# A change to a kernel

A Trainium2 kernel in Tile. Each change is traced through the code before it is run; then its result is given, and at the end why.

## The inputs

From the reference program:

~~~python
D_MODEL = 1024
BATCH = 1
SEQ = 512
DEPTH = 2
DEC_BATCH = 8
DEC_SEQ = 4
PAST_LEN = 512
PAGE_SIZE = 128
N_MIXERS = 2
N_ATTN_LAYERS = (DEPTH + 1) // 2
N_RET_LAYERS = DEPTH // 2
ATT_HEADS = 8
ATT_KV_HEADS = 2
ATT_HEAD_DIM = D_MODEL // ATT_HEADS
ATT_GROUP = ATT_HEADS // ATT_KV_HEADS
IDX_HEADS = 4
IDX_DIM = 64
TOPK_MAX = 256
Q_BLOCK = 128
ATT_SPLITS = (ATT_HEADS * ATT_HEAD_DIM, ATT_KV_HEADS * ATT_HEAD_DIM, ATT_KV_HEADS * ATT_HEAD_DIM,
              IDX_HEADS * IDX_DIM, IDX_DIM, IDX_HEADS)
ATT_IN_DIM = sum(ATT_SPLITS)
NUM_BUCKETS = 32
MAX_DISTANCE = 128
RET_HEADS = D_MODEL // 256
RET_KEY_DIM = D_MODEL // RET_HEADS
RET_VAL_DIM = 2 * RET_KEY_DIM
RET_CHUNK = 128
RET_IN_DIM = 2 * RET_HEADS * RET_KEY_DIM + 2 * RET_HEADS * RET_VAL_DIM
D_FF = 4 * D_MODEL
EPS = 1e-6
kernel_name = "dsa_retention_hybrid_step"
F32 = jnp.float32
_drawn_inputs = setup_inputs
def setup_inputs(seed: int = 0) -> dict:
    key = jax.random.key(seed)
    ks = jax.random.split(key, 20)
    n_pages = PAST_LEN // PAGE_SIZE
    n_used = DEC_BATCH * n_pages
    n_phys = n_used + n_used // 4
    nrm = lambda kk, shape, s: jax.random.normal(kk, shape, F32) * s
    page_table = jax.random.permutation(ks[0], n_phys)[:n_used].reshape(DEC_BATCH, n_pages).astype(jnp.int32)
    return {
        "x_prompt": nrm(ks[1], (BATCH, SEQ, D_MODEL), 1.0),
        "x_sample": nrm(ks[2], (DEC_BATCH, DEC_SEQ, D_MODEL), 1.0),
        "cache_k": nrm(ks[3], (N_ATTN_LAYERS, n_phys, PAGE_SIZE, ATT_KV_HEADS, ATT_HEAD_DIM), 1.0),
        "cache_v": nrm(ks[4], (N_ATTN_LAYERS, n_phys, PAGE_SIZE, ATT_KV_HEADS, ATT_HEAD_DIM), 1.0),
        "cache_kidx": nrm(ks[5], (N_ATTN_LAYERS, n_phys, PAGE_SIZE, IDX_DIM), 1.0),
        "state_ret": nrm(ks[6], (N_RET_LAYERS, DEC_BATCH, RET_HEADS, RET_KEY_DIM, RET_VAL_DIM), 0.1),
        "page_table": page_table,
        "rel_bias": nrm(ks[7], (NUM_BUCKETS, ATT_HEADS), 0.3),
        "ln_mix": 1.0 + nrm(ks[8], (DEPTH, D_MODEL), 0.01),
        "ln_mlp": 1.0 + nrm(ks[9], (DEPTH, D_MODEL), 0.01),
        "att_w_in": nrm(ks[10], (N_ATTN_LAYERS, D_MODEL, ATT_IN_DIM), D_MODEL ** -0.5),
        "att_q_gain": 1.0 + nrm(ks[11], (N_ATTN_LAYERS, ATT_HEAD_DIM), 0.01),
        "att_k_gain": 1.0 + nrm(ks[12], (N_ATTN_LAYERS, ATT_HEAD_DIM), 0.01),
        "att_w_out": nrm(ks[13], (N_ATTN_LAYERS, ATT_HEADS * ATT_HEAD_DIM, D_MODEL), (ATT_HEADS * ATT_HEAD_DIM) ** -0.5),
        "ret_w_in": nrm(ks[14], (N_RET_LAYERS, D_MODEL, RET_IN_DIM), D_MODEL ** -0.5),
        "ret_w_out": nrm(ks[15], (N_RET_LAYERS, RET_HEADS * RET_VAL_DIM, D_MODEL), (RET_HEADS * RET_VAL_DIM) ** -0.5),
        "mlp_w_in": nrm(ks[16], (DEPTH, D_MODEL, D_FF), D_MODEL ** -0.5),
        "mlp_w_out": nrm(ks[17], (DEPTH, D_FF, D_MODEL), D_FF ** -0.5),
    }
def setup_inputs(seed=0):
    import zlib
    import numpy as np
    out = dict(_drawn_inputs(seed))
    spreads = {}
    factors = {'ln_mlp': 4.383, 'att_q_gain': 8.0, 'att_k_gain': 6.089}
    for name, (base, spread) in spreads.items():
        noise = np.random.default_rng([zlib.crc32(name.encode()), seed]).standard_normal(out[name].shape)
        drawn = base * np.exp(spread * noise) if base else spread * noise
        out[name] = __import__('jax').numpy.asarray(drawn.astype(out[name].dtype))
    for name, factor in factors.items():
        out[name] = (out[name] * factor).astype(out[name].dtype)
    return out
~~~

## The kernel

This version passes the check below. Parts that the changes do not touch are left out, as marked.

~~~python
import math
from contextlib import ExitStack, contextmanager
import numpy as np
import concourse.bass as bass
import concourse.tile as tile
from concourse import mybir
from concourse._compat import with_exitstack
from concourse.masks import make_identity
import concourse._compat as _compat
def _warn_once_fixed(msg, *args, **kwargs):
    kwargs.pop("level", None)
_compat.warn_once_per_call_stack = _warn_once_fixed
# ... lines 13 to 18 left out
FT = mybir.dt.float32
# ... lines 20 to 23 left out
OP = mybir.AluOpType
# ... lines 25 to 29 left out
NS = NB * TS
T = SP + NS
# ... lines 32 to 120 left out
def decoder_step(ctx, tc, x_prompt, x_sample, cache_k, cache_v, cache_kidx, state_ret, page_table,
# ... lines 122 to 126 left out
    V, A, G, PE, SY = nc.vector, nc.scalar, nc.gpsimd, nc.tensor, nc.sync
    base = ctx.enter_context(tc.tile_pool(name="base", bufs=1))
    wp = ctx.enter_context(tc.tile_pool(name="wp", bufs=2))
    tmp = ctx.enter_context(tc.tile_pool(name="tmp", bufs=2))
    dram = ctx.enter_context(tc.tile_pool(name="dram", bufs=1, space=bass.MemoryType.DRAM))
    PS = {}
    psum = ctx.enter_context(tc.tile_pool(name="psum", bufs=2, space=bass.MemoryType.PSUM))
    def ps_mm():
        return psum.tile([128, 2, 512], FT, name="mm", tag="mm")
    def ps_a():
        return psum.tile([128, 512], FT, name="pa", tag="pa")
    def ps_b():
        return psum.tile([128, 512], FT, name="pb", tag="pb")
# ... lines 140 to 152 left out
    def open_operands(first, hs):
        if first:
            xc = ctx.enter_context(tc.tile_pool(name="xc", bufs=28, side="right"))
            PS["xs"] = (xc, "xs", 28)
        st = ExitStack()
        PS["fast"] = st.enter_context(tc.tile_pool(name="fast", bufs=1, side="right"))
        PS["hs"] = hs
        return st
    def halves(ps, rows=slice(0, 128)):
        return ps[rows, :, :HALF] if len(ps.shape) == 3 else two(ps[rows])
    def two(ap):
        return ap.rearrange("p (c n) -> p c n", c=2)
# ... lines 165 to 175 left out
    follow, side, held = [], [], []
# ... lines 177 to 184 left out
    def finish(evac, i, ps):
        g = evac(i, ps)
        if g is not None:
            next(g)
            follow.append(g)
# ... lines 190 to 198 left out
    def tick():
        more()
        release()
        for s in side:
# ... lines 203 to 207 left out
    def drain(first, other=(), share=1.0):
        spent = since = 0.0
        while first:
            gens = other if other and spent > 0 else first
            try:
                t = next(gens[0])
                spent += t if gens is first else -t / share
# ... lines 215 to 221 left out
    xsp = inputs.enter_context(tc.tile_pool(name="xsp", bufs=16, side="right"))
# ... lines 223 to 231 left out
    for c in range(4):
        xin.append([hs_tile(FT)[:, :512].rearrange("p (b d) -> p b d", b=2) for _ in range(2)])
# ... lines 234 to 236 left out
        if c % 2 == 0:
            xin_s.append(hs_tile(FT)[:NS, :512])
            SY.dma_start(xin_s[-1], x_sample[:, :, 256 * c:256 * (c + 2)].rearrange("b t d -> (b t) d"))
    ident = base.tile([128, 128], FT, name="ident")
    make_identity(nc, ident)
    ones = base.tile([128, 128], FT, name="ones")
    G.memset(ones, 1.0)
    warm = base.tile([1, 1], FT, name="warm")
    A.activation(warm, ones[:1, :1], AF.Square)
    xT = [base.tile([128, T], FT, name=f"x{k}") for k in range(KT)]
    XS = [None] * KT
    acc = base.tile([128, TP], FT, name="acc")
    G.memset(acc, 0.0)
    gains = base.tile([128, 34], FT, name="gains")
    RB = base.tile([128, T], FT, name="RB")
    v1 = base.tile([128, 8], FT, name="v1")
    cr = base.tile([128, NCR], FT, name="cr")
    ca = ap.tile([128, NCA - NCR], FT, name="ca")
    ptab = base.tile([1, NB * NPG], I32, name="ptab")
    def cst(name, rows=128):
        lo, hi = _CA[name]
        return cr[:rows, lo:hi] if hi <= NCR else ca[:rows, lo - NCR:hi - NCR]
    def rsqrt(x, w):
        y, a = w
        V.tensor_scalar(y.bitcast(I32), x.bitcast(I32), 1, None, op0=OP.logical_shift_right)
        V.tensor_scalar(y.bitcast(I32), y.bitcast(I32), -1.0, 1597463007.0, op0=OP.mult, op1=OP.add)
        for _ in range(3):
            V.tensor_tensor(a, y, y, op=OP.mult)
# ... lines 265 to 272 stand in the diff
        for i, src in enumerate(srcs):
            for j in range(4):
                PE.matmul(ps[32 * j:32 * (j + 1), :QT], ones[:, :32], src[:, QT * j:QT * (j + 1)],
                          start=(i == 0), stop=(i == len(srcs) - 1), skip_group_check=True, tile_position=(0, 32 * j))
        w = tmp.tile([128, T], FT, name="rw", tag="sq").rearrange("p (i n) -> p i n", i=4)
        V.tensor_scalar(w[:, 0], ps[:, :QT], 1.0 / n, EPS, op0=OP.mult, op1=OP.add)
        return rsqrt(w[:, 0], (w[:, 1], w[:, 2]))
    def spread_rows(r, dst):
        pp = ps_a(), ps_b()
        for j in range(4):
            PE.matmul(pp[j // 2][:, QT * (j % 2):QT * (j % 2 + 1)], ident[:, 32 * j:32 * j + 1].to_broadcast([128, 128]), r,
                      start=True, stop=True)
        A.activation(dst[:, :HALF], pp[0][:, :HALF], AF.Copy)
        V.tensor_copy(dst[:, HALF:], pp[1][:, :HALF])
    def token_sums(src):
        ps = ps_b()
        for b in range(5):
            PE.matmul(ps[:, b:b + 1], src[:, 128 * b:128 * (b + 1)], ones[:, 0:1], start=True, stop=True)
        return ps
    def spread(r):
        pa, pb = ps_a(), ps_b()
        for b in range(4):
            PE.matmul(pa[:, 128 * b:128 * (b + 1)], r[:, b:b + 1].to_broadcast([128, 128]), ident, start=True, stop=True)
# ... lines 296 to 311 stand in the diff
        else:
            spread_rows(r, RB)
        norm["pending"] = False
# ... lines 315 to 321 stand in the diff
        xh, xl = XS[k] = (xs_tile(), xs_tile())
        g = gains[:, gi * 8 + k:gi * 8 + k + 1]
        A.activation(xh, xT[k], AF.Identity, scale=g)
        V.scalar_tensor_tensor(xl, xT[k], g, xh.bitcast(FT), op0=OP.mult, op1=OP.subtract)
        square_x(k, KT if gi == 0 else KT - 2)
    late = []
    def square_x(k, n=KT - 2):
        sq = tmp.tile([128, T], FT, name="sq")
        A.activation(sq, xT[k], AF.Square)
        if k >= n:
            late.append(sq)
        elif k == 0:
            G.tensor_copy(acc[:, :T], sq)
        else:
            G.tensor_tensor(acc[:, :T], sq, acc[:, :T], op=OP.add)
    XC = [{} for _ in range(KT // 2)]
    XP = [None] * KT
    def take_pair(k, gi):
        g = gains[:, gi * 8 + k:gi * 8 + k + 1]
        lo, hi = slice(0, HALF), slice(HALF, T)
        def split(h, l, x):
            A.activation(h, x, AF.Identity, scale=g)
            V.scalar_tensor_tensor(l, x, g, h.bitcast(FT), op0=OP.mult, op1=OP.subtract)
        if k % 2 == 0:
            a, b = xs_tile(), hs_tile()
# ... lines 347 to 355 left out
    def combine(i, gi):
        lo, hi = slice(0, HALF), slice(HALF, T)
        x0, x1 = hs_tile(FT), hs_tile(FT)
        for k, x in ((2 * i, x0), (2 * i + 1, x1)):
            A.activation(x, xT[k], AF.Identity, scale=gains[:, gi * 8 + k:gi * 8 + k + 1])
# ... lines 361 to 367 left out
        for src, names in ((t, ("t3", "t4")), (n, ("n1", "n2"))):
            h, l = xs_tile(), xs_tile()
            split_into(h, l, src)
            XC[i].update({names[0]: (h[:, lo], l[:, lo]), names[1]: (h[:, hi], l[:, hi])})
            yield 0.8
    def split_w(view, eng):
# ... lines 374 to 378 left out
        A.activation(h, view, AF.Copy)
        eng.tensor_tensor(l, view, h.bitcast(FT), op=OP.subtract)
        return h, l
    def block(src, k0, nk, c0, cols, xs, evac, m=128, eng=None):
        raw = {}
        def view():
            if "v" not in raw:
                t = raw_tile()
                raw["v"] = t[:, :nk * cols].rearrange("p (k c) -> p k c", k=nk)
                SY.dma_start(raw["v"], src[128 * k0:128 * (k0 + nk), c0:c0 + cols]
# ... lines 389 to 391 left out
        def unit(u):
            got = {}
            def split():
                got["w"] = split_w(view()[:, :, m * per * u:m * per * (u + 1)], eng or V)
                yield nk * per * m / 128 * 0.75
            def parts():
                xx = xs() if callable(xs) else xs
                for t in range(per):
                    yield from tile_of(got["w"], xx, t, m, evac, per * u + t)
            return dict(load=view, split=split, parts=parts, rest=lambda: [])
        return [unit(u) for u in range(cols // (m * per))]
    def tile_of(hl, xs, t, m, evac, i):
        ps = ps_mm()
        n = len(xs)
        for k in range(n):
            xh, xl = xs[k]
            for w, xx in ((hl[0], (xh, xl)), (hl[1], (xh,))):
                for x in xx:
                    for c in range(2):
                        PE.matmul(ps[:m, c, :HALF], w[:, k, m * t:m * (t + 1)],
                                  x[c] if isinstance(x, tuple) else x[:, HALF * c:HALF * (c + 1)],
                                  start=(k == 0 and w is hl[0] and x is xh),
                                  stop=(k == n - 1 and w is hl[1]))
            if k % 2:
# ... lines 416 to 422 stand in the diff
                yield 1.5
    def fast_block(src, c0, evac):
        got, W = {}, {}
        def view():
            if "v" not in got:
                got["v"] = raw_tile().rearrange("p (k c) -> p k c", k=8)
                SY.dma_start(got["v"], src[:, c0:c0 + 256].rearrange("(k p) c -> p k c", p=128))
            return got["v"]
        def split():
            fp = PS["fast"]
            v = view().rearrange("p (i j) (f c) -> p i j f c", j=2, f=2)
            a11, a21, a12, a22 = (v[:, :, j, f, :] for j in range(2) for f in range(2))
            def part(name, a):
                W[name] = [fp.tile([128, 4, 128], FR, name=n, tag=n, bufs=b) for n, b in (("sh", 6), ("sl", 5))]
                split_into(*W[name], a)
            def add(a, b):
                t = fp.tile([128, 4, 128], FT, name="ss", tag="ss", bufs=3)
                V.tensor_tensor(t, a, b, op=OP.add)
                return t
            part("a11", a11)
            yield 1.5
            part("s3", add(a11, a21))
            yield 1.5
            s1 = add(a21, a22)
# ... lines 447 to 457 left out
        def product(ps, w, x, first=False):
# ... lines 459 to 464 left out
        lo, hi = slice(0, HALF), slice(HALF, T)
        def parts():
            ps = got["ps"] = ps_mm()
# ... lines 468 to 470 left out
            A.activation(r0[:, lo], P, AF.Copy)
            yield 1.5
            product(N, "s3", "t3", True)
            A.activation(r1[:, hi], N, AF.Copy, scale=-1.0)
            yield 1.5
            product(P, "s2", "n2")
            A.activation(r1[:, lo], P, AF.Copy, scale=-1.0)
            yield 1.5
            Q = ps_a()[:, :HALF]
# ... lines 480 to 497 left out
    def run(units):
        ahead, after = [], []
        lead = 0.0
        todo = iter(range(len(units)))
        def prepare():
            nonlocal lead
            while lead < 9.0:
                if not ahead:
                    i = next(todo, None)
                    if i is None:
                        return
                    for u in units[i:i + 3]:
                        u["load"]()
                    ahead.append(units[i]["split"]())
                try:
                    lead += next(ahead[0])
                except StopIteration:
                    ahead.pop(0)
        for u in units:
            u.get("before", int)()
            prepare()
            for n, t in enumerate(u["parts"]()):
                lead -= t
                tick()
                if n % 2 and after:
                    after.pop(0)()
                    lead -= 1.5
                    tick()
                prepare()
            after += u["rest"]()
        for f in after:
            f()
            tick()
    def dense8(src, c0, cols, evac, m=128, eng=None):
        return block(src, 0, 8, c0, cols, XS, evac, m, eng)
    def dense4(src, k0, xs, evac, eng=None):
        return block(src, k0, 4, 0, 512, xs, evac, eng=eng) + \
            block(src, k0, 4, 512, 512, xs, lambda m, ps: evac(m + 4, ps), eng=eng)
    def add_to_x(done=None):
        def evac(m, ps):
            V.tensor_tensor(two(xT[m]), halves(ps), two(xT[m]), op=OP.add)
            if done:
                return done(m)
        return evac
    def split_into(dst_h, dst_l, src):
        A.activation(dst_h, src, AF.Copy)
        V.tensor_tensor(dst_l, src, dst_h.bitcast(FT), op=OP.subtract)
    if True:
        w_in = att_w_in[0]
        pg = ps_a()
        PE.transpose(pg[:, :34], grow, ident[:34, :34])
        V.tensor_copy(gains, pg[:, :34])
        for k in range(KT):
            ps = ps_mm()
            for b in range(4):
                src = xin[k // 2][b // 2][:, b % 2, 128 * (k % 2):128 * (k % 2 + 1)]
                PE.transpose(ps[:, 0, 128 * b:128 * (b + 1)], src, ident)
            PE.transpose(ps[:, 1, :NS], xin_s[k // 4][:, 128 * (k % 4):128 * (k % 4 + 1)], ident[:NS, :NS])
            V.tensor_copy(xT[k][:, :SP], ps[:, 0, :])
            V.tensor_copy(xT[k][:, SP:], ps[:, 1, :NS])
            take_x(k, 0)
# ... lines 559 to 565 stand in the diff
            rb = ap.tile([32, HEADS], FT, name="rb")
            SY.dma_start(rb, rel_bias)
            for c, (lo, hi) in enumerate(((0, 512), (512, NBK))):
                n = hi - lo
                oh = ap.tile([128, 1280], FT, name="oh", tag="P", bufs=3)[:32, :1024].rearrange("p (a n) -> p a n", a=2)
                SY.dma_start(oh[:, :, :n], c_bkt[:, :, lo:hi])
                yield 0.1
                pbk = ps_a()
                PE.matmul(pbk[:8, :n], rb, oh[:, 0, :n], start=True, stop=True)
                brow = ap.tile([8, 512], FT, name="brow", tag="KT", bufs=5)
                V.tensor_tensor(brow[:, :n], pbk[:8, :n], oh[:8, 1, :n], op=OP.add)
                SY.dma_start(brow_s[:, lo:hi], brow[:, :n])
                yield 0.5
        def repeat_bias():
            SY.dma_start(brow_d, brow_s[:, None, :].to_broadcast([HEADS, 128, NBK]))
            yield 0.1
        qiT = [hs_tile(FT) for _ in range(2)]
        kw = hs_tile(FT)[:68]
        kiT = hs_tile(FT)
        kitok = ap.tile([128, 5, 68], FT, name="kitok")
        SC, ready = {}, set()
        nmask = ap.tile([128, 1152], BF, name="nmask")
        qis = ap.tile([128, 2, 4, 32], FT, name="qis")
        G.memset(qis, 0.0)
# ... lines 590 to 595 stand in the diff
                PE.matmul(pq[:, :NS], cst("seldup")[r], qiT[i][r, SP:], start=True, stop=True)
                hi = 2 * i + s
                V.tensor_copy(qis[:, :, :, 4 * hi:4 * hi + 4],
                              pq[:, :NS].rearrange("p (g j t) -> p g j t", g=2, j=4))
        def ev_kw(i, ps):
            V.tensor_tensor(two(kw), halves(ps, slice(0, 68)), two(RB[:68]), op=OP.mult)
            yield
            for c, (lo, hi) in enumerate(((0, 512), (512, T))):
                ps = ps_a()
                PE.matmul(ps[:, :hi - lo], cst("seldup", 64), kw[:64, lo:hi], start=True, stop=True)
                A.activation(kiT[:, lo:hi], ps[:, :hi - lo], AF.Copy)
            ps = ps_b()
            for b in range(5):
                n = 128 if b < 4 else NS
                PE.transpose(ps[:n, 68 * b:68 * (b + 1)], kw[:, 128 * b:128 * b + n], ident[:68, :68])
            A.activation(kitok[:, :4, :], ps[:, :272].rearrange("p (b d) -> p b d", b=4), AF.Copy)
# ... lines 612 to 620 stand in the diff
            for hi in range(4):
                r0 = 64 * (hi % 2)
                ps = ps_a()
                PE.matmul(ps[:, :W], qiT[hi // 2][r0:r0 + 64, 128 * blk:128 * (blk + 1)],
                          kiT[r0:r0 + 64, :W], start=True, stop=True)
                rl = ap.tile([128, 1280], FT, name="rl", tag="P", bufs=3)[:, :W]
                A.activation(rl, ps[:, :W], AF.Relu)
                wi = kitok[:, blk, 64 + hi:65 + hi]
                if hi == 0:
                    V.tensor_scalar(sc, rl, wi, None, op0=OP.mult)
                else:
                    V.scalar_tensor_tensor(sc, rl, wi, sc, op0=OP.mult, op1=OP.add)
                yield W / 600
            V.tensor_tensor(sc[:, W - 128:], sc[:, W - 128:], cst("upto"), op=OP.min)
            ready.add(blk)
        def select(blk):
            m8 = ap.tile([128, 8], FT, name=f"m8{blk}")
            W = 128 * (blk + 1)
            while blk not in ready:
                yield 0.5
            sc = SC[blk]
            for _ in range(TOPK // 8):
                with background():
                    V.max(out=m8, in_=sc)
                    V.match_replace(out=sc, in_to_replace=m8, in_values=sc, imm_value=TAKEN)
                yield W / 480
            o = BLK_OFF[blk] - 128
# ... lines 648 to 655 left out
        def load_kidx():
            kid["t"] = raw_tile().rearrange("p (b n d) -> p b n d", b=NB, n=NPG)
            for j in range(NB * NPG):
                r = SY.value_load(ptab[0:1, j:j + 1], min_val=0, max_val=cache_k.shape[1] - 1)
                pages.append(r)
# ... lines 661 to 664 left out
        def sample_scores():
            while len(ready) < 3:
                yield 0.5
            for gr in range(2):
                ps = ps_b()
                PE.matmul(ps[:, :4], ei[:, gr, :], kitok[:NS, 4, 64:68], start=True, stop=True)
                wj = tmp.tile([128, 4], FT, name="wj")
                wc = tmp.tile([128, 1], FT, name="wc")
# ... lines 673 to 677 left out
            for gr in range(2):
                kis = []
                for j in range(4):
# ... lines 681 to 685 left out
                    if j % 2 == 0:
                        kis.append(hs_tile(FT)[:, :512].rearrange("p (i n) -> p i n", i=2))
                    A.activation(kis[-1][:, j % 2, :], ps[:, :256], AF.Copy)
                    yield 0.2
                pi = ps_mm()
                for n in range(NPG):
                    r = slice(64 * (n % 2), 64 * (n % 2) + 64)
# ... lines 693 to 702 left out
                rls.append(rl)
                yield 1.0
            pscore = ps_mm()
# ... lines 706 to 720 left out
            for _ in range(TOPK_S // 8):
                with background():
                    V.max(out=s8, in_=ss[:, :T])
                    V.match_replace(out=ss[:, :T], in_to_replace=s8, in_values=ss[:, :T], imm_value=TAKEN)
                yield 1.3
            V.max(out=s8, in_=ss[:, :T])
            V.memset(s8[:, TOPK_S % 8:], DUMMY)
            V.match_replace(out=ss, in_to_replace=s8, in_values=ss, imm_value=TAKEN)
            V.tensor_scalar(nsel, ss[:, :T], PRESENT, None, op0=OP.is_gt)
            yield 1.6
        kT = [ap.tile([128, T], FT, name=f"kT{g}") for g in range(KVH)]
        ve = ap.tile([128, 5], FT, name="ve")
        vtok = ap.tile([128, 5, 256], FT, name="vtok")
        def head_norm(ps, gain, out):
            z = hs_tile(FT)
            A.activation(two(z), halves(ps), AF.Copy)
            A.activation(acc[:, :T], z, AF.Square)
            yield
            s = token_sums(acc)
            vv = tmp.tile([128, 8], FT, name="vv")
            V.scalar_tensor_tensor(vv[:, :5], s[:, :5], 1.0 / 128, ve[:, :5], op0=OP.mult, op1=OP.add)
            r = rsqrt_columns(vv[:, :5], 5)
            for _ in range(16):
                yield
# ... lines 745 to 757 stand in the diff
            yield from head_norm(ps, gains[:, 33:34], kT[g])
            yield
            ktok = ap.tile([128, 5, 128], FT, name="ktok", tag="ktok")
            to_tokens(kT[g], ktok)
            SY.dma_start(k_prompt[0, 0, :, g, :].rearrange("(b p) d -> p b d", p=128), ktok[:, :4, :])
# ... lines 763 to 771 stand in the diff
        gq = ap.tile([128, 1], FT, name="gq")
        V.tensor_scalar(gq, gains[:, 32:33], 128.0 ** -0.5, None, op0=OP.mult)
        Qs = []
        for g in range(KVH):
            t = ap.tile([128, 2, 4, HEADS, TS], FT, name=f"Qs{g}")
            G.memset(t, 0.0)
            Qs.append(t)
        qT = {}
        qv = ap.tile([128, 4, 5], FT, name="qv")
        G.memset(qv, 1.0)
        qw = ap.tile([128, 4, 5], FT, name="qw")
        SQ = [None] * 4
        QR = [None] * 2
        def ev_q(h, ps):
            q = qT[h] = hs_tile(FT)
            sq = SQ[h % 4] = hs_tile(FT)
            A.activation(two(sq), halves(ps), AF.Square)
            A.activation(two(q), halves(ps), AF.Identity, scale=gq)
            yield
            if h % 4 == 3:
                g = h // 4
                yield
                pa, pb = ps_a(), ps_b()
                for lo, hi, pp in ((0, SP, pa), (SP, T, pb)):
                    for i in range(4):
# ... lines 797 to 799 left out
                A.activation(rows[:, :SP], pa, AF.Copy)
                V.tensor_copy(rows[:, SP:], pb[:, :NS])
                yield
                pa, pb = ps_a(), ps_b()
                for b in range(4):
                    PE.transpose(pa[:, 128 * b:128 * (b + 1)], rows[:, 128 * b:128 * (b + 1)], ident)
                PE.transpose(pb[:NS, :128], rows[:, SP:], ident)
                V.scalar_tensor_tensor(qv[:, :, :4], pa.rearrange("p (b h d) -> p h b d", b=4, h=4)[:, :, :, 0], 1.0 / 128,
                                       ve[:, None, :4].to_broadcast([128, 4, 4]), op0=OP.mult, op1=OP.add)
                V.scalar_tensor_tensor(qv[:NS, :, 4], pb[:NS, :128].rearrange("p (h d) -> p h d", h=4)[:, :, 0], 1.0 / 128,
                                       ve[:NS, 4:5].to_broadcast([NS, 4]), op0=OP.mult, op1=OP.add)
                r = ap.tile([128, 4, 5], FT, name=f"qr{g}")
                rsqrt(qv.rearrange("p h b -> p (h b)"), [t.rearrange("p h b -> p (h b)") for t in (r, qw)])
# ... lines 813 to 821 left out
                pq = ps_b()
                PE.matmul(pq[:, :128], ones[:NS, :], dq.rearrange("p h n -> p (h n)"), start=True, stop=True)
                for i in range(4):
                    V.tensor_tensor(Qs[g][:, :, :, 4 * g + i, :],
                                    qT[4 * g + i][:, SP:].rearrange("p (g j t) -> p g j t", g=2, j=4),
                                    pq[:, 32 * i:32 * (i + 1)].rearrange("p (g j t) -> p g j t", g=2, j=4), op=OP.mult)
                ready.add(f"queries{g}")
        OS = {}
        def prompt_heads(hs):
            H = {}
            def masks(h):
                s = H[h] = {}
                s["strip"] = ap.tile([128, 512], FT, name="strip", bufs=2)
                SY.dma_start(s["strip"], bass.AP(tensor=brow_d.tensor, offset=brow_d.offset + h * 128 * NBK + 131,
                                                 ap=[[NBK - 1, 128], [1, 512]]))
                P = ap.tile([128, 1280], FT, name="P", tag="P", bufs=3)
                s["P"] = [P[:, BLK_OFF[blk]:BLK_OFF[blk] + 128 * (blk + 1)] for blk in range(4)]
                for blk in (3, 2, 1, 0):
                    ri = QR[h // 4][1][:, h % 4, blk:blk + 1]
                    if blk > 1:
                        A.activation(s["P"][blk], s["strip"][:, 384 - 128 * blk:], AF.Identity, scale=ri)
                    else:
                        G.tensor_scalar(s["P"][blk], s["strip"][:, 384 - 128 * blk:], ri, 1.0, op0=OP.mult, op1=OP.mult)
                    if blk:
                        o = BLK_OFF[blk] - 128
                        G.tensor_tensor(s["P"][blk], s["P"][blk], nmask[:, o:o + 128 * (blk + 1)], op=OP.add)
            def softmax(h):
                s = H[h]
# ... lines 850 to 860 stand in the diff
                    V.scalar_tensor_tensor(mx[:, c], mx[:, c], -1.0, r[:, c], op0=OP.mult, op1=OP.mult)
                    A.activation(P, P, AF.Exp, bias=mx[:, c], scale=r[:, c], accum_out=sm[:, c])
                    V.reciprocal(sm[:, c], sm[:, c])
                    V.tensor_scalar(P, P, sm[:, c], None, op0=OP.mult)
                    yield 0.22 * (blk + 1)
            def values(h):
                s = H[h]
                PT = []
                for j in range(4):
                    n = 128 * (4 - j)
                    ps = ps_b()
                    for blk in range(j, 4):
                        PE.transpose(ps[:, 128 * (blk - j):128 * (blk - j + 1)],
                                     s["P"][blk][:, 128 * j:128 * (j + 1)], ident)
                    t = ap.tile([128, n], FT, name=f"PT{j}", tag="KT", bufs=5)
                    if j % 2:
                        V.tensor_copy(t, ps[:, :n])
                    else:
                        A.activation(t, ps[:, :n], AF.Copy)
                    PT.append(t)
                    yield 0.06 * (4 - j)
                po = ps_a()
                for j in range(4):
                    PE.matmul(po[:, 128 * j:], vtok[:, j, 128 * (h // 4):128 * (h // 4 + 1)], PT[j],
                              start=(j == 0), stop=(j == 3))
# ... lines 886 to 915 left out
        def sample_group(gr):
            K = [gather(cache_k, 4 * gr), gather(cache_k, 4 * gr + 2)]
            Ps = ap.tile([128, T], FT, name="Ps")
            pm = ps_mm()
            for c in range(2):
                PE.matmul(pm[:, c, :HALF], el[:, gr, :], nsel[:, HALF * c:HALF * (c + 1)], start=True, stop=True)
            nb = tmp.tile([128, NS], FT, name="nb")
# ... lines 923 to 925 left out
            V.scalar_tensor_tensor(Ps[:, :HALF], pm[:, 0, :HALF], NEG, bs[:, :HALF], op0=OP.mult, op1=OP.add)
            V.scalar_tensor_tensor(Ps[:, HALF:SP], pm[:, 1, :SP - HALF], NEG, bs[:, HALF:SP], op0=OP.mult, op1=OP.add)
            V.scalar_tensor_tensor(Ps[:, SP:], pm[:, 1, SP - HALF:HALF], NEG, nb, op0=OP.mult, op1=OP.add)
            yield 0.4
            pl = ps_mm()
            for g in range(KVH):
                kts = []
                for j in range(4):
# ... lines 934 to 939 left out
                    else:
                        A.activation(t, ps, AF.Copy)
                    kts.append(t)
# ... lines 943 to 953 left out
            mx = tmp.tile([128, 1], FT, name="mxs")
            sm = tmp.tile([128, 1], FT, name="sms")
            V.tensor_tensor_reduce(out=two(Ps), in0=halves(pl), in1=two(Ps), scale=1.0, scalar=CAUSAL,
                                   op0=OP.add, op1=OP.max, accum_out=mx)
            V.tensor_scalar(mx, mx, -1.0, None, op0=OP.mult)
            A.activation(Ps, Ps, AF.Exp, bias=mx, scale=1.0, accum_out=sm)
# ... lines 960 to 969 left out
            A.activation(PTs[:, :SP], pt, AF.Copy)
# ... lines 971 to 978 left out
                for n in range(NPG) for j in (3, 2, 1, 0)])
            PE.matmul(po[:, :256], PTn, vtok[:NS, 4, :], start=False, stop=True, skip_group_check=True)
            ot = ap.tile([128, 256], FT, name="ot")
            A.activation(ot, po[:, :256], AF.Copy)
            yield 2.5
            pt = ps_b()
            for g in range(KVH):
                PE.transpose(pt[:, 128 * g:128 * (g + 1)], ot[:, 128 * g:128 * (g + 1)], ident)
            for g in range(KVH):
                V.tensor_copy(osT[:, 4 * g:4 * g + 4, 4 * gr:4 * gr + 4, :].rearrange("p h j t -> p j h t"),
                              pt[:, 128 * g:128 * (g + 1)].rearrange("p (j h t) -> p j h t", j=4, h=HEADS)
                              [:, :, 4 * g:4 * g + 4, :])
            yield 0.2
        def sample_into(h):
            s = osT[:, h].rearrange("p b t -> p (b t)")
            split_into(OS[h][0][:, SP:], OS[h][1][:, SP:], s)
        ranks = [scores(3), scores(2), scores(1)]
        early = [make_bias(), load_kidx(), repeat_bias()]
        deferred = [sample_scores()]
        picks = [select(3), select(2), select(1)]
        heads = [prompt_heads(range(4)), prompt_heads(range(4, 8))]
        def queries(g):
            units = []
            for c in range(2):
# ... lines 1003 to 1009 stand in the diff
        for w in (early, deferred, picks):
            drain(w)
        load_bs()
        side.append([[sample_select()], 1.3, 0.0])
        side.append([heads[:1], 0.9, 0.0])
        run(queries(1))
        heads[:1] = side.pop()[0]
        drain(side.pop()[0])
        drain([sample_group(0), sample_group(1)], heads, 1.0)
        for h in range(4):
            sample_into(h)
        side.append([heads, 1.6, 0.0])
        run(dense4(att_w_out[0], 0, lambda: [OS[i] for i in range(4)], add_to_x()))
        settle()
        side.clear()
        drain(heads)
        for h in range(4, 8):
            sample_into(h)
        stage.close()
        inputs.close()
        fast = open_operands(True, PS["hs"])
        run(dense4(att_w_out[0], 4, lambda: [OS[4 + i] for i in range(4)], add_to_x(lambda m: take_pair(m, 2))))
    def mlp(l, done):
        with ExitStack() as st:
# ... lines 1034 to 1036 left out
            def hidden(c, r):
# ... lines 1038 to 1040 left out
                H[c].append((hh, hl))
            def ev_first(i, ps):
                r = mp.tile([128, T], FT, name="r", tag="r", bufs=4)
                V.scalar_tensor_tensor(two(r), halves(ps), 0.0, two(RB), op0=OP.max, op1=OP.mult)
                hidden(0, r)
            def up(c):
                H[c] = []
                def ev(i, r, ps):
                    if i == 0:
                        V.scalar_tensor_tensor(r[:, :HALF], r[:, :HALF], 0.0, RB[:, :HALF], op0=OP.max, op1=OP.mult)
                        V.scalar_tensor_tensor(r[:, HALF:], ps, 0.0, RB[:, HALF:], op0=OP.max, op1=OP.mult)
                    else:
                        V.scalar_tensor_tensor(r, r, 0.0, RB, op0=OP.max, op1=OP.mult)
# ... lines 1054 to 1060 left out
            side.append([gens, 0.7, 0.0])
            def late_load(load):
                skipped = []
                def once():
                    if not skipped:
                        skipped.append(raw_tile())
                    return load()
                return once
            def combined():
                drain(gens)
                side.clear()
# ... lines 1072 to 1079 left out
            run(units)
# ... lines 1081 to 1084 left out
    with ExitStack() as st:
        rp = open_main(st, "ret", ("tz", 3), PS["xs"])
        w_in = ret_w_in[0]
# ... lines 1088 to 1091 left out
        def scale_rot():
            for i in range(2):
                V.tensor_tensor(rot[:, i, :], rot[:, i, :], RB, op=OP.mult)
        start_norm(then=scale_rot)
# ... lines 1096 to 1098 left out
        for i in range(2):
            t = rp.tile([128, 2, 2, 4, 32], FT, name=f"qarr{i}")
            G.memset(t, 0.0)
            qarr.append(t)
            t = rp.tile([128, 4, 32], FR, name=f"atsr{i}")
            A.activation(t.rearrange("p j r -> p (j r)"), ident, AF.Copy, scale=0.0)
            atsr.append(t)
        WJ, AM = (512, 384, 256, 256), (0, 512, 896, 1152)
        am = [rp.tile([128, 1408], FR, name=n) for n in ("amh", "aml")]
        for t in am:
            A.activation(t[:, AM[3]:AM[3] + 128], ident, AF.Copy, scale=0.0)
        ST = {}
        def rotated(c0, name, s, key, after):
            def ev(i, ps):
                cos, sin = two(rot[:, 0, :]), two(rot[:, 1, :])
                if i == 0:
                    out = s[key] = [rp.tile([128, T], FT, name=f"{name}{j}", bufs=1) for j in range(2)]
                    V.tensor_tensor(two(out[0]), halves(ps), cos, op=OP.mult)
                    V.tensor_tensor(two(out[1]), halves(ps), sin, op=OP.mult)
                    yield
                else:
                    out = s[key]
                    b_ = rp.tile([128, T], FT, name="rotb", tag="tz", bufs=3)
                    V.tensor_tensor(two(b_), halves(ps), sin, op=OP.mult)
                    G.tensor_tensor(out[0], out[0], b_, op=OP.subtract)
                    c_ = rp.tile([128, T], FT, name="rotc", tag="tz", bufs=3)
                    V.tensor_tensor(two(c_), halves(ps), cos, op=OP.mult)
                    G.tensor_tensor(out[1], out[1], c_, op=OP.add)
# ... lines 1127 to 1130 left out
            return dense8(w_in, c0, 256, ev)
        def project(h):
            s = ST[h] = {"v": [], "vf": None, "g": []}
            def after_k():
                kr = s["k"]
                kh, kl = s["kd"] = [rp.tile([128, 4, 256], FR, name=n) for n in ("kh", "kl")]
                for jj in range(2):
                    ps = ps_a()
# ... lines 1139 to 1142 left out
                    for j in range(2):
                        jb = 2 * jj + j
                        dec = cst("kdec")[:, 4 * h + jb:4 * h + jb + 1]
                        A.activation(kh[:, jb, :], ps[:, 256 * j:256 * (j + 1)], AF.Identity, scale=dec)
# ... lines 1147 to 1150 left out
                for dt in range(2):
                    G.tensor_copy(krep[:, dt], kr[dt][:, None, SP:].to_broadcast([128, 4, NS]))
# ... lines 1153 to 1159 left out
                A.activation(kst, kf, AF.Copy)
                V.tensor_tensor(kst[64:128, :], kf[64:128, :], kst[64:128, :].bitcast(FT), op=OP.subtract)
            def after_q():
# ... lines 1163 to 1165 left out
                for dt in range(2):
                    for bb in range(2):
                        G.tensor_tensor(qa[:, dt, bb, :, 4 * bb:4 * bb + 4],
# ... lines 1169 to 1172 left out
            def ev_v(e, ps):
# ... lines 1174 to 1178 left out
                V.tensor_tensor(two(z), halves(ps), two(RB), op=OP.mult)
                vr = rp.tile([128, 4, NS], FT, name="vrep")
                G.tensor_copy(vr, z[:, None, SP:].to_broadcast([128, 4, NS]))
                yield
                pa = ps_a()
                for j in range(4):
                    PE.transpose(pa[:, 128 * j:128 * (j + 1)], z[:, 128 * j:128 * (j + 1)], ident)
                split_into(vh[:, :, 128 * e:128 * (e + 1)], vl[:, :, 128 * e:128 * (e + 1)],
                           pa.rearrange("p (j d) -> p j d", j=4))
                pb = ps_b()
                PE.transpose(pb[:, :128], vr.rearrange("p r n -> p (r n)"), ident)
                A.activation(vf[:, 128 * e:128 * (e + 1)], pb[:, :128], AF.Copy)
                if e == 3:
                    vst = s["vst"] = rp.tile([128, 512], FR, name="vst", bufs=1)
                    A.activation(vst, vf, AF.Copy)
# ... lines 1194 to 1198 left out
            for half in range(2):
                v += dense8(w_in, 2048 + 512 * h + 256 * half, 256, lambda i, ps, o=2 * half: ev_v(o + i, ps))
            return kq + v if h else v + kq
        def gate(h):
            def ev_g(i, ps):
                u = rp.tile([128, T], FT, name="gu", tag="tz", bufs=3)
                V.tensor_tensor(two(u), halves(ps), two(RB), op=OP.mult)
                g = hs_tile(FT)
                A.activation(g, u, AF.Sigmoid)
                G.tensor_tensor(g, g, u, op=OP.mult)
                ST[h]["g"].append(g)
            units = []
            for half in range(2):
                units += dense8(w_in, 4096 + 512 * h + 256 * half, 256, ev_g)
            return units
        def core(h):
# ... lines 1215 to 1220 left out
            def load_state(bb):
                S0 = []
                for jp in range(2):
# ... lines 1224 to 1227 left out
                    S0.append(t)
                state[bb] = S0
            for j in range(4):
                n = 128 * (4 - j)
                ps = ps_a()
# ... lines 1233 to 1244 left out
            aw = tmp.tile([128, NS], FT, name="aw", tag="aw", bufs=1)
            ah = tmp.tile([128, NS], FR, name="ah", tag="ah", bufs=1)
            V.tensor_tensor(aw, ps[:, :NS], cst("atts")[:, 32 * h:32 * h + 32], op=OP.mult)
            A.activation(ah, aw, AF.Copy)
# ... lines 1249 to 1253 left out
            po = ps_a()
# ... lines 1255 to 1280 left out
            A.activation(os_, po, AF.Copy)
            yield 1.0
            osT = rp.tile([128, 4, NS], FT, name="osT")
            for e in range(4):
                ps = ps_b()
                for j in range(4):
                    for v, a in ((vh, am[0]), (vh, am[1]), (vl, am[0])):
                        PE.matmul(ps[:, SP - WJ[j]:], v[:, j, 128 * e:128 * (e + 1)], a[:, AM[j]:AM[j] + WJ[j]],
                                  start=(j == 0 and v is vh and a is am[0]), stop=(j == 3 and v is vl))
                    if j == 1:
                        yield 1.1
                if e == 0:
                    pt = ps_a()
# ... lines 1294 to 1302 left out
                sq = acc if e == 0 else tmp.tile([128, T], FT, name="sq")
                A.activation(sq[:, :SP], ps, AF.Square)
                A.activation(sq[:, SP:T], osT[:, e, :], AF.Square)
                if e:
                    G.tensor_tensor(acc[:, :T], sq, acc[:, :T], op=OP.add)
                yield 0.65
            for dt in range(2):
                ps = ps_b()
                for j in range(4):
                    for k, v in ((kh, vh), (kh, vl), (kl, vh)):
                        PE.matmul(ps, k[:, j, 128 * dt:128 * (dt + 1)], v[:, j, :],
                                  start=(j == 0 and k is kh and v is vh), stop=(j == 3 and k is kl))
                    yield 0.65
                so = rp.tile([128, 512], FT, name="so", tag="tz", bufs=3)
                A.activation(so, ps, AF.Copy)
# ... lines 1318 to 1323 left out
            for e in range(4):
# ... lines 1325 to 1328 left out
                s["o"].append((oh_, ol_))
# ... lines 1330 to 1333 left out
        def during(units, gens, rate):
            side.append([gens, rate, 0.0])
            run(units)
            settle()
            drain(gens)
            side.clear()
        run(project(0))
# ... lines 1341 to 1348 left out
    run(final)
    settle()
    def emit(m):
        yield
        pa, pb = ps_a(), ps_b()
        for b in range(4):
            PE.transpose(pa[:, 128 * b:128 * (b + 1)], xT[m][:, 128 * b:128 * (b + 1)], ident)
        PE.transpose(pb[:NS, :128], xT[m][:, SP:], ident)
        y = hs_tile(FT)[:, :SP]
        ys = tmp.tile([NS, 128], FT, name="ys", bufs=1)
        A.activation(y, pa, AF.Copy)
        V.tensor_copy(ys, pb[:NS, :128])
# ... lines 1361 to 1373 left out
def kernel(**inputs):
# ... lines 1375 to 1380 left out
    for name in _INS + _CONSTS:
        a = np.ascontiguousarray(given[name])
        arrays[f"in_{name}_dram"] = a
        args.append(nc.dram_tensor(f"in_{name}_dram", a.shape, mybir.dt.from_np(a.dtype), kind="ExternalInput").ap())
    for i, (shape, dtype) in enumerate(_OUTS):
        dt = mybir.dt.from_np(np.dtype(dtype))
        args.append(nc.dram_tensor(f"out_{i}_dram", shape, dt, kind="ExternalOutput").ap())
# ... lines 1388 to 1391 left out
~~~

## The check

Each version is built for the chip and then run in the instruction-level simulator with its race detector on. The run must end, and the outputs must be finite and agree with the reference within bounds. A version can fail by a data race, a semaphore race, a deadlock, NaN or inf, wrong values, a read of memory that it has not written, or a refusal by the build. The simulator fills memory that was never written with NaN and refuses most reads of bytes that still belong to an earlier tile. Tile gives a tile its slot at its first write; tiles of one tag take their slots in the order in which the code first writes them, while other ready work may be reordered; a deadlock over slots is found when the kernel is built.

## Change 1, to the kernel above

~~~diff
--- before.py
+++ after.py
@@ -265,8 +265,9 @@
             V.scalar_tensor_tensor(a, a, -0.5, x, op0=OP.mult, op1=OP.mult)
             V.scalar_tensor_tensor(y, a, 1.5, y, op0=OP.add, op1=OP.mult)
         return y
-    def rsqrt_columns(x, n):
-        return rsqrt(x, [tmp.tile([128, 20], FT, name=m)[:, :n] for m in ("rsy", "rsa")])
+    def rsqrt_columns(x, n, y=None):
+        w = [tmp.tile([128, 20], FT, name=m)[:, :n] for m in (("rsa",) if y is not None else ("rsy", "rsa"))]
+        return rsqrt(x, w if y is None else [y] + w)
     QT = T // 4
     def row_rsqrt(srcs, n):
         ps = ps_b()
@@ -296,16 +297,16 @@
         PE.matmul(pb[:, :NS], r[:NS, 4:5].to_broadcast([NS, 128]), ident[:NS, :NS], start=True, stop=True)
         return pa, pb[:, :NS]
     def finish_norm(columns, then):
-        if columns:
+        if columns is not None:
             ps = token_sums(acc)
             V.tensor_scalar(v1[:, :5], ps[:, :5], 1.0 / D, EPS, op0=OP.mult, op1=OP.add)
-            r = rsqrt_columns(v1[:, :5], 5)
+            r = rsqrt_columns(v1[:, :5], 5, columns)
         else:
             r = row_rsqrt([acc] + late, D)
             late.clear()
         for _ in range(3):
             yield
-        if columns:
+        if columns is not None:
             a, b = spread(r)
             A.activation(RB[:, :512], a, AF.Copy)
             V.tensor_copy(RB[:, 512:], b)
@@ -315,7 +316,7 @@
         if then:
             yield
             then()
-    def start_norm(columns=False, then=None):
+    def start_norm(columns=None, then=None):
         norm["pending"] = True
         follow.append(finish_norm(columns, then))
     def take_x(k, gi):
@@ -416,7 +417,7 @@
                 if k == n - 1:
                     if norm["pending"]:
                         z = PS["main"].tile([128, T], FT, name="early", tag=PS["early"][0], bufs=PS["early"][1])
-                        A.activation(two(z), halves(ps), AF.Copy)
+                        A.activation(two(z[:m]), halves(ps, slice(0, m)), AF.Copy)
                         ps = z
                     held.append((evac, i, ps))
                     release()
@@ -559,7 +560,8 @@
         SY.dma_start(ca, c_all[:, NCR:])
         SY.dma_start(cr, c_all[:, :NCR])
         SY.dma_start(ptab, page_table.rearrange("b n -> (b n)").rearrange("(o n) -> o n", o=1))
-        start_norm(columns=True)
+        rcol = ap.tile([128, 5], FT, name="rcol")
+        start_norm(columns=rcol)
         brow_s = dram.tile([HEADS, NBK], FT, name="brow_s")
         brow_d = dram.tile([HEADS, 128, NBK], FT, name="brow_d")
         def make_bias():
@@ -590,6 +592,10 @@
         def ev_qi(i, ps):
             V.tensor_tensor(two(qiT[i]), halves(ps), two(RB), op=OP.mult)
             yield
+            if i:
+                side.append([ranks, 2.0, 0.0])
+                side.append([deferred, 0.7, 0.0])
+                side.append([picks, 1.0, 0.0])
             for s in range(2):
                 pq = ps_b()
                 r = slice(64 * s, 64 * s + 64)
@@ -612,9 +618,6 @@
             A.activation(kitok[:NS, 4, :], ps[:NS, 272:340], AF.Copy)
             SY.dma_start(kidx_prompt[0, 0].rearrange("(b p) d -> p b d", p=128), kitok[:, :4, :64])
             SY.dma_start(kidx_sample[0].rearrange("b t d -> (b t) d"), kitok[:NS, 4, :64])
-            side.append([ranks, 2.0, 0.0])
-            side.append([deferred, 0.7, 0.0])
-            side.append([picks, 1.0, 0.0])
         def scores(blk):
             W = 128 * (blk + 1)
             sc = SC[blk] = ap.tile([128, 512], FT, name="sc", tag="KT", bufs=5)[:, :W]
@@ -745,13 +748,18 @@
             a, b = spread(r)
             V.scalar_tensor_tensor(out[:, :SP], z[:, :SP], gain, a, op0=OP.mult, op1=OP.mult)
             V.scalar_tensor_tensor(out[:, SP:], z[:, SP:], gain, b, op0=OP.mult, op1=OP.mult)
-        def to_tokens(src, dst):
+        def to_tokens(src, dst, scale=None):
             pa, pb = ps_a(), ps_b()
             for b in range(4):
                 PE.transpose(pa[:, 128 * b:128 * (b + 1)], src[:, 128 * b:128 * (b + 1)], ident)
             PE.transpose(pb[:NS, :128], src[:, SP:], ident)
-            A.activation(dst[:, :4, :], pa.rearrange("p (b d) -> p b d", b=4), AF.Copy)
-            A.activation(dst[:NS, 4, :], pb[:NS, :128], AF.Copy)
+            if scale is None:
+                A.activation(dst[:, :4, :], pa.rearrange("p (b d) -> p b d", b=4), AF.Copy)
+                A.activation(dst[:NS, 4, :], pb[:NS, :128], AF.Copy)
+                return
+            for b in range(4):
+                A.activation(dst[:, b, :], pa[:, 128 * b:128 * (b + 1)], AF.Identity, scale=scale[:, b:b + 1])
+            A.activation(dst[:NS, 4, :], pb[:NS, :128], AF.Identity, scale=scale[:NS, 4:5])
         def ev_k(g, ps):
             if g == 0:
                 V.tensor_scalar(ve, v1[:, :5], EPS, None, op0=OP.mult)
@@ -763,9 +771,9 @@
             SY.dma_start(k_sample[0, :, :, g, :].rearrange("b t d -> (b t) d"), ktok[:NS, 4, :])
         def ev_v(g, ps):
             z = hs_tile(FT)
-            V.tensor_tensor(two(z), halves(ps), two(RB), op=OP.mult)
+            A.activation(two(z), halves(ps), AF.Copy)
             yield
-            to_tokens(z, vtok[:, :, 128 * g:128 * (g + 1)])
+            to_tokens(z, vtok[:, :, 128 * g:128 * (g + 1)], rcol)
             if g:
                 SY.dma_start(v_prompt[0, 0].rearrange("(b p) g d -> p b (g d)", p=128), vtok[:, :4, :])
                 SY.dma_start(v_sample[0].rearrange("b t g d -> (b t) (g d)"), vtok[:NS, 4, :])
@@ -850,11 +858,13 @@
                 mx = tmp.tile([128, 4], FT, name="mx")
                 sm = tmp.tile([128, 4], FT, name="sm")
                 r = QR[h // 4][0][:, h % 4, :]
+                pm, pq = ps_mm(), ps_a()
+                banks = {3: pm[:, 0, :512], 2: pm[:, 1, :384], 1: pq[:, :256], 0: pq[:, 256:384]}
                 for blk in (3, 2, 1, 0):
                     W = 128 * (blk + 1)
                     c = slice(blk, blk + 1)
                     P = s["P"][blk]
-                    ps = ps_a()
+                    ps = banks[blk]
                     PE.matmul(ps[:, :W], qT[h][:, 128 * blk:128 * (blk + 1)], kT[h // 4][:, :W], start=True, stop=True)
                     V.tensor_tensor_reduce(out=P, in0=ps[:, :W], in1=P, scale=1.0, scalar=CAUSAL,
                                            op0=OP.add, op1=OP.max, accum_out=mx[:, c])
@@ -1003,7 +1013,7 @@
                 units += dense8(w_in, 512 * g + 256 * c, 256, lambda i, ps, c=c: ev_q(4 * g + 2 * c + i, ps), eng=V if g else G)
             return units
         side.append([early, 0.7, 0.0])
-        run(dense8(w_in, 1536, 256, ev_qi) + dense8(w_in, 1792, 68, ev_kw, m=68) + dense8(w_in, 1024, 256, ev_k, eng=G)
+        run(dense8(w_in, 1792, 68, ev_kw, m=68) + dense8(w_in, 1536, 256, ev_qi) + dense8(w_in, 1024, 256, ev_k, eng=G)
             + dense8(w_in, 1280, 256, ev_v, eng=G) + queries(0))
         settle()
         side.clear()
~~~

### Trace

1. Hunks in diff order.
 - `rsqrt_columns` takes an optional `y`; with it only tag `rsa` is drawn from `tmp`.
 - `finish_norm` and `start_norm`: `columns` becomes a destination tile or None.
 - `tile_of`: the early copy out of PSUM covers rows `0:m` only.
 - New `rcol` [128,5] in pool `ap`, passed to `start_norm`.
 - The three `side.append` lines move from `ev_kw` to `ev_qi` with i=1.
 - `to_tokens` gains `scale`; `ev_v` copies unscaled and passes `rcol`.
 - `softmax` takes one `mm` tile (2 banks) and one `pa` tile for four blocks.
 - `run(...)`: the 68-column unit now comes before `ev_qi`.

2. The square-root path. With `y=rcol`, `w` holds one tile `rsa[:, :5]`, and `[y] + w` has two members, matching `y, a = w`. The first write to `rcol` is `V.tensor_scalar(y.bitcast(I32), x.bitcast(I32), 1, ...)`, a full write of 128x5, and `x` is `v1[:, :5]`, written one line earlier. Are all rows of column 4 finite? `token_sums` reads `acc[:, 512:640]`, and columns from T upward were cleared by `G.memset(acc, 0.0)`, so those rows give EPS and its inverse root, about 1000. Without `y` the list is `("rsy", "rsa")` as before, so `head_norm` is unaffected. `spread(r)` now reads `rcol`, which holds the same values.

3. Truth tests. `columns is not None` appears in both places. The printed call for retention is `start_norm(then=scale_rot)`, giving None, hence the row path. The MLP's call is in omitted lines. For the attention norm `late` is empty, because `take_x(k, 0)` calls `square_x(k, KT)` and no k reaches 8.

4. Unit order and the early copy. Which tile meets `norm["pending"]`? Its eight k give four yields per tile, and the copy happens before the fourth. `finish_norm` has three yields before its spread, so the tile at the head of the run plausibly still meets pending. That is now the m=68 tile. Its PSUM rows 68 to 127 are not written by `ps[:m, c, :HALF]`. A full `halves(ps)` would read them; the new line uses `halves(ps, slice(0, m))`, the 3-D branch `ps[0:68, :, :HALF]`, and `two(z[:m])` has shape [68,2,HALF]. `ev_kw` then gets the 2-D `z` and reads `halves(ps, slice(0, 68))`, which becomes `two(z[0:68])`. Written rows equal read rows. For m=128 the slice is the whole tile.

5. Does anything use `ev_kw`'s or `ev_qi`'s results too soon? `scores(3)` reads `qiT[0..1]`, `kiT`, `kitok`; `sample_scores` reads `qis` and `kitok[:NS, 4, 64:68]`. The appends stand in the resumed half of `ev_qi(1)`, after both `qiT` writes. The `qis` copies follow in the same resumption with no yield between, and side generators are advanced by `for s in side` after `more()` in `tick`. `ev_kw` is held earlier by two whole tiles, about eight ticks, and has one yield, so `kiT` and `kitok` are traced long before. Even where chip timing differs, the semaphores come from the tile accesses in traced order. How `more()` picks from `follow` is in omitted lines; the eight-tick distance leaves little room for inversion.

6. `hs_tile` order: formerly `qiT0, qiT1, kw, kiT`, now `kw, kiT, qiT0, ...`, subject to the held halves. The same number live together, and `kw` does not depend on any `qiT`. No cycle is visible.

7. The `ev_v` path. `z` is now raw, and `to_tokens(z, ..., rcol)` transposes it so tokens lie on partitions. Block b, partition p is token 128b+p, and `token_sums` puts that token's sum at `[p, b]`. So `scale=scale[:, b:b+1]` is the right value, and 128x1 matches the [128,128] input; the tail uses `scale[:NS, 4:5]` on NS rows. `RB[:, t]` was the broadcast of the same number, so the values agree to rounding. ScalarE takes a [P,1] pointer as scale and reads PSUM, by the Trainium skill's ScalarE page. Does anything overwrite `rcol` before then? It is used under that one name and only `finish_norm` writes it.

8. `softmax` banks. Block 3: `pm[:, 0, :512]`, W=512. Block 2: `pm[:, 1, :384]`, W=384. Block 1: `pq[:, :256]`. Block 0: `pq[:, 256:384]`, W=128. All `ps[:, :W]` fit, and each matmul stays in one 2 KiB bank. The VectorE reduce takes one PSUM input, `ps`, the other being `P` in SBUF.

9. Blocks 1 and 0 share a bank. Could the block 0 matmul's `start=True` damage block 1? The PSUM page says it clears bits, not data, and block 1's group is one closed matmul, so nothing accumulates later. Could TensorE write columns 256:384 while VectorE reads columns 0:256? That would be a bank collision, but both belong to one tile, and same-bank accesses by two engines within a tensor are serialised. Blocks 3 and 2 lie in different banks.

10. PSUM capacity: 2x2 + 2 + 2 = 8 banks, unchanged. Slots: `mm` now also serves `softmax`, across a yield. During `run(queries(1))`, tile A holds one slot and `pm` the other; tile B can follow A's evacuation. `pm` needs only the block 2 matmul and reduce, whose inputs are `qT`, `kT` and the mask tile `P`; none depends on a later `mm` tile. In `sample_group`, the mask `pm` is read out before `yield 0.4`, then `pl` spans yields beside one softmax `pm`: two slots. `pl` waits on transposed keys, not on a third `mm` tile. `pq` is first written at block 1 and read out by block 0, waiting for no other `pa` tile. No cycle closes in the printed lines.

11. Space: `rcol` is 20 bytes of data per partition before padding; no total can be formed.

12. Weighing. The riskiest new access is the early copy for m=68, closed by `halves(ps, slice(0, m))`; next are the `mm` slots held across a yield by `softmax`, where no dependence on a later tile was found. The residual doubt is a slot cycle through omitted lines. The forecast is a pass.

Verdict before the run: it passes the check (chance of passing: 77 in 100).

### Result

The version passed the check. It also gave the right result on a Trainium2 chip.

## Why change 1 passed

A near version read memory that it had not written, or went out of bounds:

~~~text
RuntimeError: Attempt to read data for psum tensor mm_299 (id: 10) accessed memory that's potentially conflicting with
  - mm_221 (line 135, id: 8)
~~~

From that version to this one:

~~~diff
--- before.py
+++ after.py
@@ -418,5 +418,5 @@
                     if norm["pending"]:
                         z = PS["main"].tile([128, T], FT, name="early", tag=PS["early"][0], bufs=PS["early"][1])
-                        A.activation(two(z), halves(ps), AF.Copy)
+                        A.activation(two(z[:m]), halves(ps, slice(0, m)), AF.Copy)
                         ps = z
                     held.append((evac, i, ps))
~~~

The change could most easily have broken in `tile_of`. `run(...)` now starts with `dense8(w_in, 1792, 68, ev_kw, m=68)`, so the 68-row tile is the one that meets `norm["pending"]` and is copied out early. Its matmuls write only `ps[:m, c, :HALF]`, rows 0 to 67. The passing line copies `halves(ps, slice(0, m))` into `two(z[:m])`, so the rows read are the rows written. `ev_kw` later uses only `halves(ps, slice(0, 68))`.

The near version differs in that one line. Its `halves(ps)` takes the default `slice(0, 128)`, so it also reads rows 68 to 127. The message says a read of `mm_299` met bytes that still belong to `mm_221`, an earlier tile. It names no instruction, but the one-line difference leaves that `A.activation` as the reader.

The rule, from the check and the message: in the simulator most reads may not cover bytes of a slot that the present tile has not written.

In the kernel before the change the full-height copy stood too. There `ev_qi` came first with m=128, which fills all rows, and the 68-row tile came third, likely after the norm was done. On a chip the extra rows would likely have gone unused; the near version there was not run.

The trace in hindsight. The forecast was right. Step 4 decided it: it counted 68 written rows against 128 read by a full `halves(ps)`, and closed the copy with `halves(ps, slice(0, m))`, which is the near version's fault. Step 4 left open whether the first tile "plausibly still meets pending"; the near run's refusal shows that it does. Steps 5 (`more()`), 6 (`hs_tile`) and 10 (the rest of `sample_group`) leaned on left-out lines. The pass settles for this build that no slot cycle closes; the bank that blocks 1 and 0 share also ran correctly on the chip.

To carry over. When units of different heights are reordered, check each copy that depends on position, such as an early evacuation of PSUM, for rows that the new first tile's matmuls do not write.
